# A change to a kernel

A Trainium2 kernel in Tile. Each change is traced through the code before it is run; then its result is given, and at the end why.

## The inputs

From the reference program:

~~~python
D_MODEL = 1024
BATCH = 1
SEQ = 512
DEPTH = 2
N_META = 16
D_MIX = D_MODEL
D_CONV = D_MIX // 2
CONV_WIDTH = 31
N_HEADS = 8
HEAD_DIM = 64
D_ATTN = N_HEADS * HEAD_DIM
N_IDX_HEADS = 8
IDX_DIM = 64
TOPK_MAX = 256
ROPE_THETA = 10000.0
Q_BLOCK = 64
POS_BLOCK = 128
LN_EPS = 1e-5
IDX_SCALE = IDX_DIM ** -0.5
IDX_W_SCALE = N_IDX_HEADS ** -0.5
DEEPNORM_ALPHA = (2.0 * DEPTH) ** 0.25
DEEPNORM_BETA = (8.0 * DEPTH) ** -0.25
IN_SIZES = [D_CONV, D_CONV, D_CONV, D_ATTN, D_ATTN, D_ATTN, D_ATTN,
            N_IDX_HEADS * IDX_DIM, IDX_DIM, N_IDX_HEADS]
D_IN = sum(IN_SIZES)
IN_SPLITS = [sum(IN_SIZES[:i + 1]) for i in range(len(IN_SIZES) - 1)]
DEPTH_2 = 1
ATT_HEADS = 8
ATT_KV_HEADS = 2
ATT_HEAD_DIM = 64
ATT_GROUP = ATT_HEADS // ATT_KV_HEADS
ATT_Q_DIM = ATT_HEADS * ATT_HEAD_DIM
ATT_KV_DIM = ATT_KV_HEADS * ATT_HEAD_DIM
WINDOW = 128
ATT_BLOCK = 128
ROPE_DIM = ATT_HEAD_DIM // 4
ROPE_THETA_2 = 500000.0
GLA_HEADS = 4
GLA_KEY_DIM = D_MODEL // 2
EPS = 1e-6
def setup_inputs(seed=0):
    out = dict(first_inputs(seed))
    for name, value in second_inputs(seed + 1).items():
        if name != "x":
            out[name + "_2"] = value
    return out
def setup_inputs(seed=0):
    import zlib
    import numpy as np
    out = dict(_drawn_inputs(seed))
    spreads = {}
    factors = {'conv_b': 8.0,
     'conv_ln_g': 8.0,
     'conv_ln_b': 8.0,
     'post_ln_g': 2.948,
     'post_ln_b': 2.848,
     'attn_sink_2': 64.0,
     'norm_ple_2': 10.952,
     'gla_gate_up_fwd_2': 4.27,
     'gla_gate_bias_fwd_2': 2.753,
     'gla_gate_up_bwd_2': 5.565,
     'gla_gate_bias_bwd_2': 2.76,
     'gla_norm_2': 4.999,
     'norm_ffn_2': 3.688}
    for name, (base, spread) in spreads.items():
        noise = np.random.default_rng([zlib.crc32(name.encode()), seed]).standard_normal(out[name].shape)
        drawn = base * np.exp(spread * noise) if base else spread * noise
        out[name] = __import__('jax').numpy.asarray(drawn.astype(out[name].dtype))
    for name, factor in factors.items():
        out[name] = (out[name] * factor).astype(out[name].dtype)
    return out
~~~

## The kernel

This version passes the check below. Parts that the changes do not touch are left out, as marked.

~~~python
import contextlib
import itertools
import math
import numpy as np
import concourse.bass as bass
import concourse.tile as tile
from concourse import mybir
F32 = mybir.dt.float32
F32R = mybir.dt.float32r
I32 = mybir.dt.int32
U32 = mybir.dt.uint32
BF16 = mybir.dt.bfloat16
# ... lines 13 to 15 left out
PSUM = bass.MemoryType.PSUM
DRAM = bass.MemoryType.DRAM
D = 1024
S = 512
NM = 16
L = S + NM
KT = D // 128
# ... lines 23 to 26 left out
BIG = 1e30
NEG_MARK = -3e38
WCOL = dict(a=0, g=512, zc=1024, q=1536, k=2048, v=2560, za=3072, qi=3584, kiwi=4096)
def constants():
# ... lines 31 to 38 left out
    fill = np.zeros((128, L), f)
    fill[:, L - 128:] = np.where(c <= p, 0.0, -BIG)
    base = np.eye(128, dtype=f)
    c1 = np.concatenate([cosT, sinT, fill, fill - f(BIG)], 1)
# ... lines 43 to 52 left out
    same = (p // 64) == (c // 64)
    tri_f = np.where(same & (p <= c), 1.0 / 16, 0).astype(f)
    tri_b = np.where(same & (p >= c), 1.0 / 16, 0).astype(f)
    after = np.where(p > c, 1, 0).astype(f)
    wm = np.concatenate([np.where(c >= p, 0, -BIG), np.zeros((128, 128)), np.where(c <= p, 0, -BIG)], 1)
    c2 = np.concatenate([perm, tri_f, tri_b, after, wm, invc[:, None], sgn[:, None]], 1)
    c3 = np.concatenate([np.tile(np.arange(512), (128, 1)), 128 * np.arange(4)[None, :] + p], 1)
    return dict(c_base=base.astype(f), c_1=np.ascontiguousarray(c1, dtype=f), c_2=np.ascontiguousarray(c2, dtype=f),
                c_3=np.ascontiguousarray(c3, dtype=f))
class Net:
    def __init__(self, tc, I, out, dbg=None, upto=99):
# ... lines 64 to 71 stand in the diff
        self.pos = 0
    def levels(self, *names):
        base = max([self.tc.cur_priority] + list(getattr(self, "prio", {}).values()))
        self.prio = {n: base + 20000 * k for k, n in enumerate(names)}
        self.cur = None
    @contextlib.contextmanager
    def lvl(self, name):
        old = self.cur
        self.go(name)
        yield
        self.go(old)
    def go(self, name):
        if self.cur is not None:
            self.prio[self.cur] = self.tc.cur_priority
        self.tc.cur_priority = self.prio[name]
        self.cur = name
    def sb(self, shape, name, tag=None, bufs=None, dt=F32):
        kw = {}
        if bufs is not None:
            kw["bufs"] = bufs
        return self.pool.tile(shape, dt, name=name, tag=tag or name, **kw)
    def ps(self, shape, name="s", tag="s", bufs=4):
        return self.psum.tile(shape, F32, name=name, tag=tag, bufs=bufs)
    def dump(self, name, ap):
        if self.dbg is not None and name in self.dbg:
            self.nc.sync.dma_start(self.dbg[name], ap)
    def bg(self, n):
        for _ in range(min(n, len(self.bgq) - self.pos)):
# ... lines 100 to 102 left out
    def load_w(self, w2d, c0, n, kt=KT, half=False):
        with self.lvl("w"):
            raw = self.sb([128, kt, n], "raw", bufs=3)
            wv = w2d.rearrange("(t p) c -> p t c", p=128)[:, :, c0:c0 + n]
            if half:
                self.nc.sync.dma_start(raw[:, 0:kt // 2], wv[:, kt // 2:])
                self.nc.sync.dma_start(raw[:, kt // 2:], wv[:, 0:kt // 2])
            else:
                self.nc.sync.dma_start(raw, wv)
        return raw
    def split_w(self, raw_view, kt=KT, m=128):
        nc = self.nc
        with self.lvl("w"):
            wh = self.sb([128, kt, m], "wh", bufs=3, dt=F32R)
            wl = self.sb([128, kt, m], "wl", bufs=3, dt=F32R)
            nc.scalar.copy(wh, raw_view)
            nc.vector.tensor_sub(wl, raw_view, wh.bitcast(F32))
        return wh, wl
    def proj(self, w, m, x, kt, segs):
        nc = self.nc
        wh, wl = w
        xh, xl = x
        n = segs[0][1] - segs[0][0]
        ps = self.ps([128, len(segs), 512], "pp", "pp", 2)
# ... lines 127 to 133 left out
    def proj_tiles(self, w2d, c0, ncol, x, kt, segs, half=False):
        for cc in range(0, ncol, 256):
            n = min(256, ncol - cc)
            raw = self.load_w(w2d, c0 + cc, n, kt, half)
# ... lines 138 to 140 left out
    def hilo(self, hi, lo, src):
        self.nc.scalar.copy(hi, src)
        self.nc.vector.tensor_sub(lo, src, hi.bitcast(F32))
    def transposes_to(self, xh, xl, col, src, rows=128):
        nc = self.nc
        for g in range(2):
            ps = self.ps([128, 4, 128], "tp")
# ... lines 148 to 152 left out
    def rope(self, ps, out, cos, sin, rows=128):
# ... lines 154 to 165 left out
        nc.scalar.activation(tmp, x, AF.Tanh, scale=0.5)
# ... lines 167 to 172 left out
    def layer(self, l):
        nc, I = self.nc, self.I
# ... lines 175 to 177 left out
        T = L - q0
# ... lines 179 to 206 left out
        cv = self.sb([128, 4, T], "cv")
# ... lines 208 to 214 left out
        def p_ag(c):
            self.go("ag")
            ps = []
            for n in ("a", "g"):
                raw = self.load_w(w_in, WCOL[n] + 128 * c, 128)
                ps.append(self.proj(self.split_w(raw), 128, hT, KT, fsegs))
            th = self.sb([128, L], "th", "rl", 3)
# ... lines 222 to 229 left out
        def p_idx():
            self.go("idx")
            raw = self.load_w(w_in, WCOL["kiwi"], 72)
# ... lines 233 to 243 left out
            for e, ps in self.proj_tiles(w_in, WCOL["qi"], 512, hT, KT, ((NM, L),)):
                self.rope(ps, qiT[:, e, :], C[:, NM:], SN[:, NM:])
        accs = [self.sb([128, NM + 128 * (i + 1) + 4], "acc", f"acc{i}") for i in range(4)]
        def scores(i):
# ... lines 248 to 263 left out
            for x0 in range(0, 4, hb):
# ... lines 265 to 269 left out
                for p in range(2):
                    rl = self.sb([128, hb, mw], "rl", bufs=3)
# ... lines 272 to 280 left out
        def topk(i):
# ... lines 282 to 296 left out
        qk = self.sb([128, 2, 4, L], "qk")
        qT, kT = qk[:, 0], qk[:, 1]
        v = self.sb([128, 4, 512], "v")
        vM = self.sb([NM, 512], "vM")
# ... lines 301 to 316 left out
                pt = self.ps([128, 4, 128], "tp")
# ... lines 318 to 328 left out
        def attn_meta():
            sm = self.sb([NM, 8, NM], "smm", "up")
# ... lines 331 to 338 left out
            mx = self.sb([NM, 8], "mxm")
# ... lines 340 to 357 left out
        def attn(i):
# ... lines 359 to 369 left out
            mx = self.sb([128, 2, 4], "mx", bufs=2)
# ... lines 371 to 378 left out
            def pv(p, x0, sm):
                pt = self.ps([128, 4, 128], "tp")
# ... lines 381 to 384 left out
                pT = self.sb([128, 4, 128], "pT", bufs=4)
# ... lines 386 to 393 left out
            for x0 in range(0, 4, hb):
# ... lines 395 to 401 left out
                for p in range(2):
                    xs = slice(x0, x0 + hb)
                    sm = big[:, 2 * ((x0 // hb) % 2) + p, :hb * mw].rearrange("p (x k) -> p x k", x=hb)
# ... lines 405 to 426 left out
            for p in range(2):
                pt = self.ps([128, 4, 128], "tp")
                for x in range(4):
                    nc.tensor.transpose(pt[:NM, x, :], smm[:, p, x, :], self.ident)
                pT = self.sb([128, 4, 128], "pT", bufs=4)
# ... lines 432 to 441 left out
        szc = self.sb([128, 4, T], "szc")
# ... lines 443 to 449 left out
                tmp = self.sb([128, T], "th", "rl", 3)
                self.silu2(seg(sza[:, e, :]), ps, seg(tmp))
        def p_zc():
            self.go("rest")
            for e, ps in self.proj_tiles(w_in, WCOL["zc"], 512, hT, KT, qsegs):
                tmp = self.sb([128, T], "th", "rl", 3)
                self.silu2(seg(szc[:, e, :]), ps, seg(tmp))
        phases = dict(ag0=lambda: p_ag(0), ag1=lambda: p_ag(1), ag2=lambda: p_ag(2), ag3=lambda: p_ag(3), idx=p_idx, sc=p_scores, topk=p_topk, k=p_k, q=p_q, v=p_v, att=p_att, za=p_za, zc=p_zc)
        for n in self.seq:
            phases[n]()
        self.go("tail")
# ... lines 461 to 466 left out
        for t in range(nt):
            ps = self.ps([128, 512], "tp")
            for c in range(4):
                nc.tensor.transpose(ps[:tw, c * 128:(c + 1) * 128], cv[:, c, t * tw:(t + 1) * tw], self.ident)
            x = self.sb([128, 512], "xct", "pT" if t < 4 else "rl", 4 if t < 4 else 3)
            nc.scalar.copy(x[:tw], ps[:tw])
            nc.vector.bn_stats(cst[:tw, t, :], ps[:tw])
            nc.vector.bn_aggr(cmv[:tw, t, :], cst[:tw, t, :])
            xt.append(x)
# ... lines 476 to 480 left out
        for c in range(4):
            pr = self.ps([128, ns, 512], "pp", "pp", 2)[:, :, :T // ns]
            for t in range(nt):
                nc.tensor.transpose(pr[:, t // per, (t % per) * tw:(t % per + 1) * tw], xt[t][:tw, c * 128:(c + 1) * 128],
                                    self.ident[:tw, :tw])
            nc.scalar.activation(seg(cv[:, c, :]), pr, AF.Identity, scale=cvec[:, c, 32:33], bias=cvec[:, c, 33:34])
            th = self.sb([128, T], "th", "rl", 3)
            self.silu2(cv[:, c, :], cv[:, c, :], th)
            nc.vector.scalar_tensor_tensor(cv[:, c, :], cv[:, c, :], 0.25, szc[:, c, :], op0=ALU.mult, op1=ALU.mult)
        yc = [self.sb([128, 4, T], n, t, dt=F32R) for n, t in (("ych", "u"), ("ycl", "szc"))]
        for c in range(4):
            self.hilo(yc[0][:, c, :], yc[1][:, c, :], cv[:, c, :])
        ya = [self.sb([128, 4, T], n, "sm", 2, dt=F32R) for n in ("yah", "yal")]
        for col, r, src in rows_out:
            pt = self.ps([128, 4, 128], "tp")
            for k in range(4):
                nc.tensor.transpose(pt[:, k, :r], src[:r, k * 128:(k + 1) * 128], self.ident[:r, :r])
            yt = self.sb([128, 4, 128], "yt", "pT", 4)
# ... lines 499 to 504 stand in the diff
            zM = self.sb([NM, D], "zM")
            stM = self.sb([NM, 8, 6], "stM", "up")
        for e, ps in self.proj_tiles(w_out, 0, D, y, KT, fsegs if q0 == 0 else ((0, S),), half=True):
            ot = self.sb([128, T], "ot", "rl", 3)
            for k in range(2):
                nc.vector.scalar_tensor_tensor(seg(ot), seg(hT[k][:, e, q0:].bitcast(F32)), ALPHA, ps if k == 0 else seg(ot),
                                               op0=ALU.mult, op1=ALU.add)
            ec = slice(e * 128, (e + 1) * 128)
            pt = self.ps([128, 4, 128], "tp")
            for i in range(4):
                c0 = NM - q0 + 128 * i
                nc.tensor.transpose(pt[:, i, :], ot[:, c0:c0 + 128], self.ident)
            nc.scalar.copy(z[:, :, ec], pt)
            for i in range(4):
                nc.vector.bn_stats(st[:, i, e, :], z[:, i, ec])
            if l == 0:
                pm = self.ps([NM, 128], "pm")
                nc.tensor.transpose(pm, ot[:, 0:NM], self.ident)
                nc.scalar.copy(zM[:, ec], pm)
                nc.vector.bn_stats(stM[:, e, :], zM[:, ec])
# ... lines 525 to 533 left out
        if l == 0:
            nc.vector.tensor_scalar(zM, zM, sc[:NM, 4, 0:1], sc[:NM, 4, 1:2], op0=ALU.mult, op1=ALU.add)
        for i in range(4):
            if i % 2 == 0:
                nc.vector.tensor_scalar(z[:, i, :], z[:, i, :], sc[:, i, 0:1], sc[:, i, 1:2], op0=ALU.mult, op1=ALU.add)
            else:
                nc.scalar.activation(z[:, i, :], z[:, i, :], AF.Identity, scale=sc[:, i, 0:1], bias=sc[:, i, 1:2])
        if l == 0:
# ... lines 542 to 545 left out
            for e in range(KT):
                nc.tensor.transpose(pm[:, e, :], zM[:, e * 128:(e + 1) * 128], self.ident[:NM, :NM])
            tm = self.sb([128, KT, NM], "tm", "rl", 3)
            nc.vector.tensor_tensor(tm, pm, gv[:, :, None].to_broadcast([128, KT, NM]), op=ALU.mult)
            nc.vector.tensor_tensor(tm, tm, bv[:, :, None].to_broadcast([128, KT, NM]), op=ALU.add)
            self.hilo(nh[:, :, 0:NM], nl[:, :, 0:NM], tm)
            for e in range(KT):
                pt = self.ps([128, 4, 128], "tp")
                for i in range(4):
                    nc.tensor.transpose(pt[:, i, :], z[:, i, e * 128:(e + 1) * 128], self.ident)
                ptf = pt.rearrange("p a b -> p (a b)")
                nc.scalar.activation(nh[:, e, NM:], ptf, AF.Identity, scale=gv[:, e:e + 1], bias=bv[:, e:e + 1])
                tt = self.sb([128, S], "tt", "rl", 3)
# ... lines 559 to 564 stand in the diff
        nc.scalar.activation(dst, src, AF.Square, accum_out=ss)
        nc.vector.tensor_scalar(ss, ss, 1.0 / D, 1e-6, op0=ALU.mult, op1=ALU.add)
        nc.scalar.activation(ss, ss, AF.Sqrt)
        nc.vector.reciprocal(ss, ss)
        nc.vector.scalar_tensor_tensor(dst, src, ss, gain, op0=ALU.mult, op1=ALU.mult)
    def to_tokens(self, ps, evac):
        nc = self.nc
        t = self.sb([128, S], "tt", "rl", 3)
        nc.scalar.copy(t, ps[:, 0, :])
        pt = self.ps([128, 4, 128], "tp")
        for i in range(4):
            nc.tensor.transpose(pt[:, i, :], t[:, 128 * i:128 * (i + 1)], self.ident)
        evac(pt)
    def rope2_tables(self):
# ... lines 579 to 581 left out
        pi = self.sb([128, S], "pi", "rl", 3, dt=I32)
        nc.sync.dma_start(pi, self.bcast(self.I["positions_2"], 128))
        ang = self.sb([128, S], "ang", "pT", 4)
        nc.vector.tensor_copy(ang, pi)
        nc.vector.tensor_scalar(ang, ang, inv, None, op0=ALU.mult)
        k = self.sb([128, S], "kk", "pT", 4)
        magic = 1.5 * 2.0 ** 23
        nc.vector.tensor_scalar(k, ang, 1.0 / (2 * math.pi), magic, op0=ALU.mult, op1=ALU.add)
        nc.vector.tensor_scalar(k, k, magic, None, op0=ALU.subtract)
        c_1 = 6.28125
        c_2 = float(np.float32(np.round((2 * math.pi - c_1) * 2 ** 20) / 2 ** 20))
        c_3 = 2 * math.pi - c_1 - c_2
# ... lines 594 to 600 left out
        nc.vector.tensor_scalar(ang, ang, math.pi / 2, None, op0=ALU.add)
        nc.vector.tensor_scalar(k, ang, math.pi, -2 * math.pi, op0=ALU.is_gt, op1=ALU.mult)
# ... lines 603 to 605 left out
    def rope2(self, ps, out):
        nc = self.nc
        t = self.sb([128, S], "tt", "rl", 3)
        nc.scalar.copy(t, ps[:, 0, :])
        pr = self.ps([128, S], "prot")
        nc.tensor.matmul(pr, self.c2[:, 0:128], t, start=True, stop=True)
        t1 = self.sb([128, S], "t1", "rl", 3)
# ... lines 613 to 615 left out
    def window_attn(self, n):
# ... lines 617 to 624 left out
        mx = self.sb([128, 2, 4], "mx", bufs=2)
        nm = self.sb([128, 2, 4], "mi", bufs=2)
        ssum = self.sb([128, 8], "ssum", bufs=2)
        sms = [self.sb([128, 4, w], "sm", bufs=2) for _ in range(2)]
# ... lines 629 to 652 left out
        for p in range(2):
            for j in range(b0, b1 + 1):
                pt = self.ps([128, 4, 128], "tp")
                for x in range(4):
                    nc.tensor.transpose(pt[:, x, :], sms[p][:, x, 128 * (j - b0):128 * (j - b0 + 1)], self.ident)
                pT = self.sb([128, 4, 128], "pT", bufs=4)
# ... lines 659 to 663 left out
        ya = self.sb([128, 8, 64], "ya", "ya", 2)
        nc.vector.tensor_tensor(ya, po, ssum[:, :, None].to_broadcast([128, 8, 64]), op=ALU.mult)
        pt = self.ps([128, 4, 128], "tp")
# ... lines 667 to 676 left out
        for _ in range(n):
            next(g, None)
    def gla_fwd(self, i):
        nc = self.nc
        tri = (self.c2[:, 128:256], self.c2[:, 256:384])
        after = self.c2[:, 384:512]
# ... lines 683 to 694 left out
        for d in range(2):
            pb = self.ps([128, 4, 128], "pb")
# ... lines 697 to 739 left out
        po = self.ps([128, 2, 512], "pp", "pp", 2)
# ... lines 741 to 753 left out
    def gla_state(self, d, i, st, new, first):
        nc = self.nc
        pst = self.ps([128, 2, 512], "pp", "pp", 2)
# ... lines 757 to 759 left out
        for h in range(4):
            o = pst[:, h // 2, (h % 2) * 256:(h % 2) * 256 + 256]
            if first:
                nc.scalar.copy(st[:, new, h, :], o)
# ... lines 764 to 766 left out
    def gla_norm(self, i, o):
        nc = self.nc
        ss = self.sb([128, 4], "gss", bufs=2)
# ... lines 770 to 776 left out
        nc.vector.tensor_tensor(ov, ov, ss[:, :, None].to_broadcast([128, 4, 256]), op=ALU.mult)
        nc.sync.dma_start(self.onorm[128 * i:128 * (i + 1)], o)
    def gla_bwd(self):
        nc = self.nc
        sbk = self.sb([128, 2, 4, 256], "sb_", "qi")
        for i in (2, 1, 0):
            op = self.sb([128, 1024], "op", "ya", 2)
# ... lines 784 to 786 left out
            po = self.ps([128, 2, 512], "pp", "pp", 2)
# ... lines 788 to 793 left out
            yield
    def second_block(self):
        nc, I = self.nc, self.I
        w_in = I["w_in_2"][0]
        self.levels("w", "crit", "main", "fill")
        self.go("main")
        seg = ((0, S),)
        self.h1d = self.dram.tile([KT, 128, S], F32, name="h1d")
# ... lines 802 to 808 stand in the diff
        nc.scalar.dma_start(self.sink, self.bcast(I["attn_sink_2"], 128))
        gw = self.sb([16, 128], "gw", "rl", 3)
        for k, n in enumerate(("norm_mix_2", "norm_ffn_2")):
            nc.scalar.dma_start(gw[8 * k:8 * k + 8], I[n].rearrange("o (t p) -> (o t) p", p=128))
        pg = self.ps([128, 2, KT], "pgw")
        nc.tensor.transpose(pg.rearrange("p a b -> p (a b)"), gw, self.ident[:16, :16])
        self.gains = self.sb([128, 2, KT], "gains")
        nc.vector.tensor_copy(self.gains, pg)
        mean = self.sb([128, 1], "mean")
        nc.vector.memset(mean, 1.0 / D)
        h = [self.sb([128, 4, S], "h1", "sm", 2) for _ in range(2)]
        pss = self.ps([128, S], "pss")
        for e in range(KT):
            pt = self.ps([128, 4, 128], "tp")
            for i in range(4):
                nc.tensor.transpose(pt[:, i, :], self.z[:, i, e * 128:(e + 1) * 128], self.ident)
            he = h[e // 4][:, e % 4, :]
            nc.scalar.activation(he, pt.rearrange("p a b -> p (a b)"), AF.Identity, scale=self.lnv[:, 0, e:e + 1],
                                 bias=self.lnv[:, 1, e:e + 1])
            nc.sync.dma_start(self.h1d[e], he)
            sq = self.sb([128, S], "sq", "rl", 3)
            nc.vector.tensor_mul(sq, he, he)
            nc.tensor.matmul(pss, mean.to_broadcast([128, 128]), sq, start=(e == 0), stop=(e == KT - 1))
        rs = self.sb([128, S], "rs2", "pT", 4)
        self.rstd(rs, pss, 1e-6)
        xT = (self.sb([128, KT, S], "xTh", "xh", dt=F32R), self.sb([128, KT, S], "xTl", "xl", dt=F32R))
        for e in range(KT):
            he = h[e // 4][:, e % 4, :]
            nc.vector.scalar_tensor_tensor(he, he, self.gains[:, 0, e:e + 1], rs, op0=ALU.mult, op1=ALU.mult)
            self.hilo(xT[0][:, e, :], xT[1][:, e, :], he)
        self.rope2_tables()
        raw = self.load_w(w_in, 512, 256)
        self.k2 = self.sb([128, S], "k2", "kiT")
        self.v2 = self.sb([128, 4, 128], "v2", "vM")
        self.q2 = self.sb([128, 4, S], "q2", "qi")
        self.rope2(self.proj(self.split_w(raw[:, :, 0:128]), 128, xT, KT, seg), self.k2)
        self.to_tokens(self.proj(self.split_w(raw[:, :, 128:256]), 128, xT, KT, seg), lambda pt: nc.scalar.copy(self.v2, pt))
        wq = w_in[:, 0:512].rearrange("(t p) (k c) -> p t k c", p=128, k=2)
        for j in range(2):
            raw = self.sb([128, KT, 2, 128], "raw", bufs=3)
            for k in range(2):
                nc.sync.dma_start(raw[:, :, k, :], wq[:, :, k, 128 * j:128 * j + 128])
            for x in range(2):
                wh = self.sb([128, KT, 2, 64], "wh", bufs=3, dt=F32R)
                wl = self.sb([128, KT, 2, 64], "wl", bufs=3, dt=F32R)
                nc.scalar.copy(wh, raw[:, :, :, 64 * x:64 * x + 64])
                nc.vector.tensor_sub(wl, raw[:, :, :, 64 * x:64 * x + 64], wh.bitcast(F32))
                w = (wh.rearrange("p t k c -> p t (k c)"), wl.rearrange("p t k c -> p t (k c)"))
                self.rope2(self.proj(w, 128, xT, KT, seg), self.q2[:, 2 * j + x, :])
        self.at = self.sb([128, 2, 4, S], "at", "qk", dt=F32R)
        self.dump("q2", self.q2)
        self.dump("k2", self.k2)
        att = self.steps(*[self.window_attn(n) for n in range(4)])
        raw = self.sb([128, KT, 48], "raw", bufs=3)
# ... lines 863 to 866 left out
        ps = self.proj(self.split_w(raw, m=48), 48, xT, KT, seg)
# ... lines 868 to 876 left out
        for e, ps in self.proj_tiles(w_in, 1280, 512, xT, KT, seg):
# ... lines 878 to 880 left out
        for e, ps in self.proj_tiles(w_in, 1792, 1024, xT, KT, seg):
            def ev(pt, e=e):
                for k in range(2):
                    nc.scalar.copy(self.gv[k][:, :, e * 128:(e + 1) * 128], pt[:, 2 * k:2 * k + 2, :])
            self.to_tokens(ps, ev)
            self.pull(att, 4)
        self.gq = self.sb([128, 4, S], "gq", "u")
        for e, ps in self.proj_tiles(w_in, 768, 512, xT, KT, seg):
            nc.scalar.activation(self.gq[:, e, :], ps[:, 0, :], AF.Copy, scale=128 ** -0.5)
            self.pull(att, 4)
        self.pull(att, 1000)
        self.dump("at", self.at.bitcast(F32))
        self.dec, self.ke = {}, {}
        self.qsb = [self.sb([128, 2, 4, 3, 64], "qsb", "sm", 2) for _ in range(2)]
        self.sf = self.sb([128, 2, 4, 256], "sf", "qi")
        gla = self.steps(*[self.gla_fwd(i) for i in range(4)], self.gla_bwd())
        gnw = self.sb([8, 128], "gnw", "rl", 3)
        nc.scalar.dma_start(gnw, I["gla_norm_2"].rearrange("o (t p) -> (o t) p", p=128))
        pg = self.ps([128, 8], "pgn")
        nc.tensor.transpose(pg, gnw, self.ident[:8, :8])
        gn = self.sb([128, 8], "gn")
        nc.vector.tensor_scalar(gn, pg, 0.5, None, op0=ALU.mult)
        at = (lambda t: self.at[:, 0, t, :], lambda t: self.at[:, 1, t, :])
        ga = self.proj_tiles(w_in, 3872, 1024, xT, KT, seg)
        ya = self.proj_tiles(I["w_branch_attn_2"][0], 0, 1024, at, 4, seg)
        self.pull(gla, 2)
        for e in range(8):
            _, pg = next(ga)
            th = self.sb([128, S], "th", "rl", 3)
            nc.scalar.activation(th, pg[:, 0, :], AF.Tanh, scale=0.5)
            _, py = next(ya)
            nc.vector.scalar_tensor_tensor(th, th, 1.0, py[:, 0, :], op0=ALU.add, op1=ALU.mult)
            nc.sync.dma_start(self.m1d[e], th)
            self.pull(gla, 2)
        self.pull(gla, 1000)
        yg = [[self.sb([128, 4, S], "yg", t, dt=F32R) for t in ts] for ts in (("u", "cv"), ("szc", "qi"))]
        for e, ps in self.proj_tiles(w_in, 2816, 1024, xT, KT, seg):
            ot = self.sb([128, 4, 128], "ot", "pT", 4)
            nc.sync.dma_start(ot, self.onorm.rearrange("(i p) d -> p i d", p=128)[:, :, e * 128:(e + 1) * 128])
            th = self.sb([128, S], "th", "rl", 3)
            sg = self.sb([128, S], "sg", "rl", 3)
            self.silu2(sg, ps[:, 0, :], th)
            pt = self.ps([128, 4, 128], "tp")
            for i in range(4):
                nc.tensor.transpose(pt[:, i, :], ot[:, i, :], self.ident)
            yt = self.sb([128, S], "yt", "rl", 3)
            nc.vector.scalar_tensor_tensor(yt, pt.rearrange("p i t -> p (i t)"), gn[:, e:e + 1], sg, op0=ALU.mult, op1=ALU.mult)
            self.hilo(yg[0][e // 4][:, e % 4, :], yg[1][e // 4][:, e % 4, :], yt)
        ygx = (lambda t: yg[0][t // 4][:, t % 4, :], lambda t: yg[1][t // 4][:, t % 4, :])
        for k in range(2):
            self.dump(f"yg{k}", yg[k][0].bitcast(F32))
        mh = self.sb([128, KT, S], "mh", "qk", dt=F32R)
        ml = [self.sb([128, 4, S], "ml", "sm", 2, dt=F32R) for _ in range(2)]
        ga = self.proj_tiles(w_in, 4896, 1024, xT, KT, seg)
        ya = self.proj_tiles(I["w_branch_gla_2"][0], 0, 1024, ygx, KT, seg)
        for e in range(8):
            m1 = self.sb([128, S], "m1", "pT", 4)
            nc.sync.dma_start(m1, self.m1d[e])
            _, pg = next(ga)
            th = self.sb([128, S], "th", "rl", 3)
            nc.scalar.activation(th, pg[:, 0, :], AF.Tanh, scale=0.5)
            _, py = next(ya)
            nc.vector.scalar_tensor_tensor(th, th, 1.0, py[:, 0, :], op0=ALU.add, op1=ALU.mult)
            nc.vector.tensor_add(th, th, m1)
            nc.scalar.activation(mh[:, e, :], th, AF.Copy, scale=0.5)
            nc.vector.scalar_tensor_tensor(ml[e // 4][:, e % 4, :], th, 0.5, mh[:, e, :].bitcast(F32), op0=ALU.mult, op1=ALU.subtract)
        mx = (lambda t: mh[:, t, :], lambda t: ml[t // 4][:, t % 4, :])
        self.experts(mx)
    def experts(self, mx):
        nc, I = self.nc, self.I
        NE, CAP = 16, 2 * S // 16
        wr = self.sb([128, KT, NE], "wr", "up")
        nc.scalar.dma_start(wr, I["w_router_2"][0].rearrange("(t p) e -> p t e", p=128))
        nc.vector.tensor_tensor(wr, wr, self.gains[:, 1, :, None].to_broadcast([128, KT, NE]), op=ALU.mult)
# ... lines 955 to 963 stand in the diff
            r = self.sb([128, S], "res", "pT", 4)
            nc.sync.dma_start(r, self.h1d[e])
            nc.vector.tensor_add(r, r, ps[:, 0, :])
            nc.tensor.matmul(pl, wr[:, e, :], r, start=(e == 0), stop=(e == KT - 1))
# ... lines 968 to 974 stand in the diff
        if self.upto < 3:
            return
        self.go("crit")
        lt = self.sb([NE, S], "lt", "acc2")
        nc.scalar.copy(lt, pl)
        mv = self.sb([128, 4, 2], "mv2")
        for i in range(4):
            nc.vector.bn_aggr(mv[:, i, :], st[:, i])
        r2 = self.sb([128, 4], "r2")
        nc.vector.tensor_mul(r2, mv[:, :, 0], mv[:, :, 0])
        nc.vector.tensor_add(r2, r2, mv[:, :, 1])
        self.rstd(r2, r2, 1e-6)
        pl = self.ps([128, 4, NE], "plog")
        for i in range(4):
            nc.tensor.transpose(pl[:, i, :], lt[:, 128 * i:128 * (i + 1)], self.ident[:NE, :NE])
        af = self.sb([128, 4, NE], "af", "taps")
        am = self.sb([128, 4], "am")
        nc.vector.tensor_tensor(af, pl, r2[:, :, None].to_broadcast([128, 4, NE]), op=ALU.mult)
        nc.vector.tensor_reduce(am, af, axis=AX.X, op=ALU.max)
        nc.vector.tensor_tensor(af, af, am[:, :, None].to_broadcast([128, 4, NE]), op=ALU.subtract)
        nc.scalar.activation(af, af, AF.Exp)
        nc.vector.tensor_reduce(am, af, axis=AX.X, op=ALU.add)
        nc.vector.reciprocal(am, am)
        nc.vector.tensor_tensor(af, af, am[:, :, None].to_broadcast([128, 4, NE]), op=ALU.mult)
# ... lines 999 to 1005 stand in the diff
        idx = self.sb([NE, CAP], "idx", "cvec", dt=U32)
        idf = self.sb([NE, 2, CAP], "idf", "acc0")
        for r in range(CAP // 8):
            v8 = vals[:, 0, 8 * r:8 * r + 8]
            nc.vector.max(v8, affT)
            nc.vector.max_index(idx[:, 8 * r:8 * r + 8], v8, affT)
            if r < CAP // 8 - 1:
                nc.vector.match_replace(affT, v8, affT, -1.0)
        nc.vector.tensor_copy(idf[:, 0, :], idx)
        nc.vector.tensor_copy(idf[:, 1, :], idx)
        nc.vector.tensor_scalar(vals[:, 1, :], vals[:, 0, :], 0.5, None, op0=ALU.mult)
        nc.vector.tensor_copy(vals[:, 0, :], vals[:, 1, :])
        self.dump("idx", idf[:, 0, :])
        self.dump("vals", vals[:, 0, :])
        pc = self.ps([128, 2, NE], "pcol")
        nc.tensor.transpose(pc[:, 0, :], idf.rearrange("p a b -> p (a b)"), self.ident[:NE, :NE])
        nc.tensor.transpose(pc[:, 1, :], vals.rearrange("p a b -> p (a b)"), self.ident[:NE, :NE])
        col = self.sb([128, 2, NE], "col")
        nc.vector.tensor_copy(col, pc)
# ... lines 1025 to 1090 stand in the diff
            xf = self.sb([128, len(NAT_T), 128], "xf", ("acc1", "acc2")[j % 2])
            for g in range(2):
                pt = self.ps([128, 4, 128], "tp")
                for k in range(4):
                    e = 4 * g + k
                    nc.tensor.transpose(pt[:, k, :], st["xr"][:, e * 128:(e + 1) * 128], self.ident)
                ptv = pt.rearrange("p t (e c) -> p t e c", e=2)
                self.hilo(xg[:, 4 * g:4 * g + 4, :, 0, :], xg[:, 4 * g:4 * g + 4, :, 1, :], ptv)
                for n, t in enumerate(NAT_T):
                    if t // 4 == g:
                        nc.scalar.copy(xf[:, n, :], pt[:, t % 4, :])
            xgs[j], xfs[j] = xg, xf
        def post_gate(e, ps):
            gl = self.sb([64, D], "glo", "cv")
            nc.scalar.copy(v2(gl), ps[64:128])
            nc.vector.tensor_add(v2(gl), v2(gl), ps[0:64])
            gates[e] = gl
        def post_silu(e):
            th = self.sb([64, D], "th", "zM")
            self.silu2(gates[e], gates[e], th)
        def post_up(e, ps):
            ul = self.sb([64, D], "ulo", "zM")
            nc.scalar.copy(v2(ul), ps[64:128])
            nc.vector.tensor_add(v2(ul), v2(ul), ps[0:64])
            gl = gates.pop(e)
            nc.vector.tensor_mul(gl, gl, ul)
            ph = self.ps([128, KT, 64], "phid")
            for t in range(KT):
                nc.tensor.transpose(ph[:, t, :], gl[:, t * 128:(t + 1) * 128], self.ident[:64, :64])
            hid = self.sb([128, KT, 2, 64], "hid", "ya", 2, dt=F32R)
            self.hilo(hid[:, :, 0, :], hid[:, :, 1, :], ph)
            hf = self.sb([128, len(NAT_T), 64], "hf", "rm", 2)
            for n, t in enumerate(NAT_T):
                nc.scalar.copy(hf[:, n, :], ph[:, t, :])
            hids[e], hfs[e] = hid, hf
        def post_down(e, ps):
            q = e % 2
            if q == 0:
                Ys[e // 2] = (self.sb([128, 2, 2, 512], "Yh", "c1", dt=F32R),
                              [self.sb([128, 512], "Yl", "pT", 4, dt=F32R) for _ in range(2)])
            Yh, Yl = Ys[e // 2]
            nc.scalar.activation(Yh[:, q], ps, AF.Copy, scale=col[:, 1, e:e + 1])
            for s in range(2):
                nc.vector.scalar_tensor_tensor(Yl[s][64 * q:64 * q + 64], ps[0:64, s, :], col[0:64, 1, e:e + 1],
                                               Yh[0:64, q, s, :].bitcast(F32), op0=ALU.mult, op1=ALU.subtract)
        ohts = {}
        def scat_init(j):
            ohts[j] = []
            for cidx in (col[:, 0, 2 * j:2 * j + 1], col[:, 0, 2 * j + 1:2 * j + 2], pcolp[:, j:j + 1]):
                t = self.sb([128, S], "oht", "rl", 3, dt=F32R)
                nc.vector.tensor_scalar(t, iota, cidx, None, op0=ALU.is_equal)
                ohts[j].append(t)
        def scat(j, i, s):
            Yh, Yl = Ys[j]
            ps = self.ps([128, 512], "psc")
            for k, (a, b) in enumerate(zip(ohts[j], (Yh[:, 0, s], Yh[:, 1, s], Yl[s]))):
# ... lines 1147 to 1150 left out
        for e in range(1, NE):
            streams += [("g", e), ("d", e - 1), ("u", e)]
        streams.append(("d", NE - 1))
        start = {st: 8 * k for k, st in enumerate(streams)}
        for j in range(NE // 2):
            st = {}
            at_step(max(start["g", 2 * j] - 22, 0), gather_rows, j, st)
            at_step(max(start["g", 2 * j] - 18, 0), gather_cols, j, st)
        step = 0
        names = {"g": "w_exp_gate_2", "u": "w_exp_up_2", "d": "w_exp_down_2"}
        def run_tasks(k):
            while True:
                due = sorted(t for t in tasks if t[0] <= k)
                if not due:
# ... lines 1165 to 1173 stand in the diff
            wv = I[names[kind]][0, e].rearrange("(t p) f -> p t f", p=128)
            ps = None
            for t in range(KT):
                run_tasks(step + (3 if kind == "d" and e not in hids else 0))
                if t % 2 == 0:
                    raw = chunk(wv[:, t:t + 2, :])
                if ps is None:
                    ps = self.ps([128, 2, 512], "pp", "pp", 2)
                if t in NAT[kind]:
                    n = NAT_T.index(t)
                    lhs = hfs[e][:, n, :] if kind == "d" else xfs[e // 2][:, n, 64 * (e % 2):64 * (e % 2) + 64]
                    for s in range(2):
                        nc.tensor.matmul(ps[0:64, s, :], lhs, raw[:, t % 2, s * 512:(s + 1) * 512], start=False, stop=False)
                else:
                    wh = self.sb([128, D], "wh", bufs=3, dt=F32R)
                    wl = self.sb([128, D], "wl", bufs=3, dt=F32R)
                    self.hilo(wh, wl, raw[:, t % 2, :])
                    lhs = (hids[e][:, t] if kind == "d" else xgs[e // 2][:, t, e % 2]).rearrange("p k c -> p (k c)")
                    for pi, w in enumerate((wh, wl)):
                        for s in range(2):
                            nc.tensor.matmul(ps[:, s, :], lhs, w[:, s * 512:(s + 1) * 512],
                                             start=(t == 0 and pi == 0), stop=(t == KT - 1 and pi == 1))
# ... lines 1196 to 1208 left out
        wv = I["w_ple_gate_2"][0].rearrange("(t p) f -> p t f", p=128)
        wp = []
        for t in range(0, KT, 2):
            raw = chunk(wv[:, t:t + 2, :])
            two = {0: "qk", 2: "xl"}.get(t)
            if two:
                both = self.sb([128, 2, 2, D], "wp", two, dt=F32R)
            for k in range(2):
                w = both[:, k] if two else self.sb([128, 2, D], "wp", ("v", "cv", "sm", "sm")[t + k - 4], 2 if t == 6 else 1, dt=F32R)
                self.hilo(w[:, 0], w[:, 1], raw[:, k, :])
# ... lines 1219 to 1251 stand in the diff
        self.hT = (self.sb([128, KT, L], "hTh", "xh", dt=F32R), self.sb([128, KT, L], "hTl", "xl", dt=F32R))
    def first_block(self):
        nc, I = self.nc, self.I
        self.ident = self.sb([128, 128], "base")
        nc.sync.dma_start(self.ident, I["c_base"])
        z = self.sb([128, 4, D], "z", "qk")
        zM = self.sb([NM, D], "zM")
        nc.sync.dma_start(zM, I["meta_tokens"])
        for i in range(4):
            nc.sync.dma_start(z[:, i, :], I["x"][0, 128 * i:128 * (i + 1), :])
        self.c1 = self.sb([128, 4, L], "c1")
        nc.scalar.dma_start(self.c1, I["c_1"].rearrange("p (a b) -> p a b", a=4))
        self.new_hT()
        self.transposes_to(*self.hT, 0, zM, NM)
        for i in range(4):
            self.transposes_to(*self.hT, NM + 128 * i, z[:, i, :])
        for l in range(2):
            self.cur = None
            self.layer(l)
    def build(self):
        tc = self.tc
        with tc.tile_pool(name="sb", bufs=1) as self.pool, tc.tile_pool(name="ps", bufs=1, space=PSUM) as self.psum, \
                tc.tile_pool(name="dr", bufs=1, space=DRAM) as self.dram:
# ... lines 1275 to 1277 left out
def kernel(**inputs):
# ... lines 1279 to 1282 left out
    arrays, I = {}, {}
    for name, a in list(inputs.items()) + list(constants().items()):
        a = np.ascontiguousarray(a)
        arrays[f"in_{name}"] = a
        I[name] = nc.dram_tensor(f"in_{name}", a.shape, mybir.dt.from_np(a.dtype), kind="ExternalInput").ap()
    out = nc.dram_tensor("out_0", (1, S, D), F32, kind="ExternalOutput").ap()
    with _tile.TileContext(nc) as tc:
        Net(tc, I, out).build()
    r = _run(nc, [arrays], core_ids=[0])
    return r.results[0]["out_0"]
~~~

## The check

Each version is built for the chip and then run in the instruction-level simulator with its race detector on. The run must end, and the outputs must be finite and agree with the reference within bounds. A version can fail by a data race, a semaphore race, a deadlock, NaN or inf, wrong values, a read of memory that it has not written, or a refusal by the build. The simulator fills memory that was never written with NaN and refuses most reads of bytes that still belong to an earlier tile. Tile gives a tile its slot at its first write; tiles of one tag take their slots in the order in which the code first writes them, while other ready work may be reordered; a deadlock over slots is found when the kernel is built. The race detector takes semaphore waits and drains, with what follows from them, as order. Queue order serves between TensorE's matmuls and transposes, except in the row-tile case below; on another engine it does not order a compute instruction's write after an earlier compute instruction's read, whatever the distance. It also counts as data races, when nothing orders them, two engines on one PSUM bank and 32-partition quadrant, reads included; two matmuls from different row tiles of one tiling mode into one bank and quadrant; and two Pool instructions in which different Q7 cores both read or both write the same 16 partitions, the cores being counted from each operand's start partition. A wait on an engine's compute instruction covers its earlier compute instructions. Most reads of SBUF or PSUM bytes last written under another tensor's name are refused, padding included.

## Change 1, to the kernel above

~~~diff
--- before.py
+++ after.py
@@ -64,8 +64,8 @@
         self.tc, self.nc, self.I, self.out, self.dbg = tc, tc.nc, I, out, dbg
         self.upto = upto
         self.bgq = []
-        self.order = ("w", "idx", "tail", "att", "proj", "ag", "topk", "rest", "conv")
-        self.early = ("cv", "sm", "raw", "u", "raw", "szc", "raw", "qi")
+        self.order = ("w", "idx", "tail", "att", "proj", "ag", "topk", "rest", "conv", "fill")
+        self.early = ("cv", "sm", "raw", "u", "raw", "szc", "raw", "qi", "qk")
         self.tseq = (1, 2, 3, 0)
         self.seq = ("idx", "sc", "k", "q", "v", "topk", "ag0", "ag1", "ag2", "ag3", "att", "za", "zc")
         self.cur = None
@@ -499,6 +499,8 @@
             nc.vector.tensor_mul(yt[:, :, :r], pt[:, :, :r], sza[:, :, col:col + r])
             self.hilo(ya[0][:, :, col:col + r], ya[1][:, :, col:col + r], yt[:, :, :r])
         y = tuple((lambda t, k=k: ya[k][:, t, :] if t < 4 else yc[k][:, t - 4, :]) for k in range(2))
+        if l == 1:
+            self.embedding_product()
         z = self.sb([128, 4, D], "z", "qk")
         st = self.sb([128, 4, 8, 6], "st")
         if l == 0:
@@ -559,6 +561,35 @@
                 nc.vector.tensor_scalar(tt, ptf, gv[:, e:e + 1], bv[:, e:e + 1], op0=ALU.mult, op1=ALU.add)
                 nc.vector.tensor_sub(nl[:, e, NM:], tt, nh[:, e, NM:].bitcast(F32))
         self.z, self.lnv = z, lnv
+    def embedding_product(self):
+        nc, I = self.nc, self.I
+        old = self.cur
+        self.go("fill")
+        self.pled = self.dram.tile([S, D], F32, name="pled")
+        pt_ = self.sb([128, 4, 256], "ptok", "zM")
+        nc.scalar.dma_start(pt_, I["p_2"][0, 0].rearrange("(i p) d -> p i d", p=128))
+        pT = self.sb([128, 2, 2, S], "pTT", "v", dt=F32R)
+        for t in range(2):
+            ps = self.ps([128, 4, 128], "tp")
+            for i in range(4):
+                nc.tensor.transpose(ps[:, i, :], pt_[:, i, t * 128:(t + 1) * 128], self.ident)
+            self.hilo(pT[:, 0, t, :], pT[:, 1, t, :], ps.rearrange("p a b -> p (a b)"))
+        raw = self.load_w(I["w_ple_2"][0], 0, D, 2)
+        w = [self.sb([128, 2, D], "wple", t, dt=F32R) for t in ("cv", "qi")]
+        for t in range(2):
+            self.hilo(w[t][:, 0], w[t][:, 1], raw[:, t, :])
+        for i in range(4):
+            tk = slice(128 * i, 128 * (i + 1))
+            for s in range(2):
+                ps = self.ps([128, 512], "pple")
+                for t in range(2):
+                    for pi, (a, b) in enumerate(((0, 0), (0, 1), (1, 0))):
+                        nc.tensor.matmul(ps, pT[:, a, t, tk], w[t][:, b, s * 512:(s + 1) * 512], start=(t == 0 and pi == 0),
+                                         stop=(t == 1 and pi == 2))
+                pe = self.sb([128, 512], "pe", "rl", 3)
+                nc.scalar.copy(pe, ps)
+                nc.sync.dma_start(self.pled[tk, s * 512:(s + 1) * 512], pe)
+        self.go(old)
     def rms(self, dst, src, gain):
         nc = self.nc
         ss = self.sb([128, 1], "ss", bufs=2)
@@ -802,7 +833,6 @@
         self.m1d = self.dram.tile([8, 128, S], F32, name="m1d")
         self.opart = [self.dram.tile([128, D], F32, name=f"opart{i}") for i in range(3)]
         self.onorm = self.dram.tile([S, D], F32, name="onorm")
-        self.pled = self.dram.tile([S, D], F32, name="pled")
         self.c2 = self.sb([128, 898], "c2", "c1")
         nc.scalar.dma_start(self.c2, I["c_2"])
         self.sink = self.sb([128, 8], "sink")
@@ -955,9 +985,12 @@
         c3 = self.sb([128, 516], "c3", "kiT")
         nc.scalar.dma_start(c3, I["c_3"])
         iota, tokid = c3[:, 0:512], c3[:, 512:516]
-        g2 = self.sb([128, D], "g2", "zM")
-        nc.scalar.dma_start(g2, self.bcast(I["norm_ffn_2"], 128))
+        g2 = [self.sb([128, 512], "g2", t) for t in ("vM", "acc3")]
+        for s in range(2):
+            nc.scalar.dma_start(g2[s], self.bcast(I["norm_ffn_2"][:, s * 512:(s + 1) * 512], 128))
         z = self.sb([128, 4, D], "z1", "xh")
+        zh = self.sb([128, 2, 4, 512], "zh", "xl", dt=F32R)
+        zl = [self.sb([128, 4, 512], "zl", t, dt=F32R) for t in ("c1", "v")]
         pl = self.ps([NE, S], "plog")
         st = self.sb([128, 4, 8, 6], "st")
         for e, ps in self.proj_tiles(I["w_out_2"][0], 0, D, mx, KT, ((0, S),)):
@@ -968,7 +1001,9 @@
             pt = self.ps([128, 4, 128], "tp")
             for i in range(4):
                 nc.tensor.transpose(pt[:, i, :], r[:, 128 * i:128 * (i + 1)], self.ident)
-            nc.scalar.copy(z[:, :, e * 128:(e + 1) * 128], pt)
+            ec, hc = slice(e * 128, (e + 1) * 128), (slice(None), slice(None), slice(e % 4 * 128, (e % 4 + 1) * 128))
+            nc.scalar.copy(z[:, :, ec], pt)
+            self.hilo(zh[:, e // 4][hc], zl[e // 4][hc], pt)
             for i in range(4):
                 nc.vector.bn_stats(st[:, i, e, :], pt[:, i, :])
         self.dump("b2h1", z)
@@ -999,7 +1034,7 @@
         pa = self.ps([NE, 4, 128], "paff")
         for i in range(4):
             nc.tensor.transpose(pa[:, i, :], af[:, i, :], self.ident)
-        affT = self.sb([NE, S], "affT", "acc3")
+        affT = self.sb([NE, S], "affT", "rl", 3)
         nc.vector.tensor_copy(affT, pa.rearrange("p a b -> p (a b)"))
         self.dump("affT", affT)
         vals = self.sb([NE, 2, CAP], "vals", "rm", 2)
@@ -1025,66 +1060,38 @@
         pcolp = self.sb([128, NE // 2], "colp")
         nc.vector.tensor_copy(pcolp[0:64], col[0:64, 0, 0::2])
         nc.vector.tensor_copy(pcolp[64:128], col[64:128, 0, 1::2])
-        pb = self.ps([128, 2, 512], "pp", "pp", 2)
-        for e in range(NE):
-            nc.tensor.matmul(pb[:, e // 8, (e % 8) * 64:(e % 8) * 64 + 64], self.ident[0:NE, e:e + 1].to_broadcast([NE, 128]),
-                             idf[:, 0, :], start=True, stop=True)
-        idxb = self.sb([128, NE * CAP], "idxb", "v")
-        nc.scalar.copy(idxb.rearrange("p (a b) -> p a b", a=2), pb)
-        self.go("main")
-        xn = [self.sb([128, 4, D], n, t, dt=F32R) for n, t in (("xnh", "xl"), ("xnl", "qk"))]
-        for i in range(4):
-            x = self.sb([128, D], "xn", "ya", 2)
-            nc.vector.scalar_tensor_tensor(x, z[:, i, :], r2[:, i:i + 1], g2, op0=ALU.mult, op1=ALU.mult)
-            self.hilo(xn[0][:, i, :], xn[1][:, i, :], x)
-        self.go("fill")
-        pt_ = self.sb([128, 4, 256], "ptok", "cv")
-        nc.scalar.dma_start(pt_, I["p_2"][0, 0].rearrange("(i p) d -> p i d", p=128))
-        pT = self.sb([128, 2, 2, S], "pTT", "c1", dt=F32R)
-        for t in range(2):
-            ps = self.ps([128, 4, 128], "tp")
-            for i in range(4):
-                nc.tensor.transpose(ps[:, i, :], pt_[:, i, t * 128:(t + 1) * 128], self.ident)
-            self.hilo(pT[:, 0, t, :], pT[:, 1, t, :], ps.rearrange("p a b -> p (a b)"))
-        raw = self.load_w(I["w_ple_2"][0], 0, D, 2)
-        w = []
-        for t in range(2):
-            wh = self.sb([128, D], "wh", bufs=3, dt=F32R)
-            wl = self.sb([128, D], "wl", bufs=3, dt=F32R)
-            self.hilo(wh, wl, raw[:, t, :])
-            w.append((wh, wl))
-        for i in range(4):
-            tk = slice(128 * i, 128 * (i + 1))
-            ps = self.ps([128, 2, 512], "pp", "pp", 2)
-            for t in range(2):
-                for pi, (a, b) in enumerate(((0, 0), (0, 1), (1, 0))):
-                    for s in range(2):
-                        nc.tensor.matmul(ps[:, s, :], pT[:, a, t, tk], w[t][b][:, s * 512:(s + 1) * 512],
-                                         start=(t == 0 and pi == 0), stop=(t == 1 and pi == 2))
-            pe = self.sb([128, D], "pe", "ya", 2)
-            nc.scalar.copy(pe.rearrange("p (a b) -> p a b", a=2), ps)
-            nc.sync.dma_start(self.pled[tk], pe)
         self.go("main")
         NAT = {"g": (2, 5), "u": (2, 5), "d": (2, 5)}
         NAT_T = (2, 5)
         v2 = lambda t: t.rearrange("p (a b) -> p a b", a=2)
         xgs, xfs, hids, hfs, gates, Ys = {}, {}, {}, {}, {}, {}
         tasks, order = [], itertools.count()
-        ctags = itertools.chain(self.early, itertools.cycle(("raw", "u", "raw", "szc", "raw", "qi")))
+        ctags = itertools.chain(self.early, itertools.cycle(("raw", "u", "raw", "szc", "raw", "qi", "qk")))
+        late = []
         def at_step(k, f, *args):
             tasks.append((k, next(order), f, args))
         def gather_rows(j, st):
+            pb = self.ps([128, 128], "pidb")
+            for k in range(2):
+                e = 2 * j + k
+                nc.tensor.matmul(pb[:, 64 * k:64 * k + 64], self.ident[0:NE, e:e + 1].to_broadcast([NE, 128]), idf[:, 0, :],
+                                 start=True, stop=True)
             oh = self.sb([128, 4, 128], "oh", "up", dt=F32R)
             for i in range(4):
-                nc.vector.tensor_scalar(oh[:, i, :], idxb[:, j * 128:(j + 1) * 128], tokid[:, i:i + 1], None, op0=ALU.is_equal)
+                nc.vector.tensor_scalar(oh[:, i, :], pb, tokid[:, i:i + 1], None, op0=ALU.is_equal)
+            pr = self.ps([128, 1], "pidb")
+            for i in range(4):
+                nc.tensor.matmul(pr, oh[:, i, :].bitcast(F32), r2[:, i:i + 1], start=(i == 0), stop=(i == 3))
+            rg = self.sb([128, 1], "rg", bufs=2)
+            nc.vector.tensor_copy(rg, pr)
             xr = self.sb([128, D], "xr", "ya", 2)
             for s in range(2):
                 ps = self.ps([128, 512], "pgat")
                 for i in range(4):
                     for k in range(2):
-                        nc.tensor.matmul(ps, oh[:, i, :], xn[k][:, i, s * 512:(s + 1) * 512], start=(i == 0 and k == 0),
+                        nc.tensor.matmul(ps, oh[:, i, :], (zh[:, s], zl[s])[k][:, i, :], start=(i == 0 and k == 0),
                                          stop=(i == 3 and k == 1))
-                nc.scalar.copy(xr[:, s * 512:(s + 1) * 512], ps)
+                nc.vector.scalar_tensor_tensor(xr[:, s * 512:(s + 1) * 512], ps, rg, g2[s], op0=ALU.mult, op1=ALU.mult)
             st["xr"] = xr
         def gather_cols(j, st):
             xg = self.sb([128, KT, 2, 2, CAP], "xg", "sm", 2, dt=F32R)
@@ -1165,9 +1172,17 @@
                     return
                 tasks.remove(due[0])
                 due[0][2](*due[0][3])
+        def slot():
+            if late:
+                return late.pop()
+            tag = next(ctags)
+            if tag == "qk":
+                both = self.sb([128, 2, 2, D], "rawe", tag)
+                late.append(both[:, 1])
+                return both[:, 0]
+            return self.sb([128, 2, D], "rawe", tag, {"raw": 3, "sm": 2}.get(tag, 1))
         def chunk(src):
-            tag = next(ctags)
-            raw = self.sb([128, 2, D], "rawe", tag, {"raw": 3, "sm": 2}.get(tag, 1))
+            raw = slot()
             nc.sync.dma_start(raw, src)
             return raw
         for kind, e in streams:
@@ -1219,33 +1234,43 @@
                 wp.append(w)
         run_tasks(10 ** 9)
         self.dump("b2h2", z)
-        g3 = self.sb([128, D], "g3", "c1")
+        gg = slot()
+        g3, g4 = gg[:, 0, :], gg[:, 1, :]
+        gf = I["norm_final_2"]
         nc.scalar.dma_start(g3, self.bcast(I["norm_ple_2"], 128))
+        nc.scalar.dma_start(g4, bass.AP(tensor=gf.tensor, offset=gf.offset, ap=[[0, 128], [1, D]]))
         pes = []
         for i in range(0, 4, 2):
             pes.append(chunk(self.pled[128 * i:128 * (i + 2)].rearrange("(i p) d -> p i d", p=128)))
-        g4 = self.sb([128, D], "g4", "zM")
-        gf = I["norm_final_2"]
-        nc.scalar.dma_start(g4, bass.AP(tensor=gf.tensor, offset=gf.offset, ap=[[0, 128], [1, D]]))
-        for i in range(4):
-            zi, pe = z[:, i, :], pes[i // 2][:, i % 2, :]
+        xs = []
+        def gate_in(i):
             x = self.sb([128, D], "xn", "ya", 2)
-            self.rms(x, zi, g3)
+            self.rms(x, z[:, i, :], g3)
             xh = self.sb([128, KT, 128], "xh", "wh", 3, dt=F32R)
             xl = self.sb([128, KT, 128], "xl", "wl", 3, dt=F32R)
             self.transposes_to(xh, xl, 0, x)
+            xs.append((xh, xl))
+        def gate_out(i):
+            zi, pe = z[:, i, :], pes[i // 2][:, i % 2, :]
+            xh, xl = xs[i]
             ps = self.ps([128, 2, 512], "pp", "pp", 2)
             for t in range(KT):
                 for pi, (a, w) in enumerate(((xh, 0), (xl, 0), (xh, 1))):
                     for k in range(2):
                         nc.tensor.matmul(ps[:, k, :], a[:, t, :], wp[t][:, w, k * 512:(k + 1) * 512], start=(t == 0 and pi == 0),
                                          stop=(t == KT - 1 and pi == 2))
-            th = self.sb([128, D], "th", "ya", 2)
+            th = self.sb([128, D], "th", "zM" if i % 2 else "c1")
             nc.scalar.activation(v2(th), ps, AF.Tanh, scale=0.5)
             nc.vector.scalar_tensor_tensor(pe, th, 1.0, pe, op0=ALU.add, op1=ALU.mult)
             nc.vector.scalar_tensor_tensor(zi, pe, 0.5, zi, op0=ALU.mult, op1=ALU.add)
             self.rms(pe, zi, g4)
             nc.sync.dma_start(self.out[0, 128 * i:128 * (i + 1), :], pe)
+        gate_in(0)
+        gate_in(1)
+        for i in range(4):
+            if i < 2:
+                gate_in(i + 2)
+            gate_out(i)
     def bcast(self, ap, n):
         return bass.AP(tensor=ap.tensor, offset=ap.offset, ap=[[0, n]] + [list(x) for x in ap.ap[1:]])
     def new_hT(self):
~~~

### Trace

1. The hunks in order.
 - `order` gains "fill"; `early` gains "qk".
 - `layer` calls `embedding_product()` when `l == 1`.
 - The new method uses tags zM, v, raw, cv, qi, rl and PSUM tag s, and writes `pled`. The second block's `pled` allocation goes.
 - In `experts`, g2 becomes two [128,512] tiles in vM and acc3. New `zh` [128,2,4,512] sits in xl, and two `zl` [128,4,512] sit in c1 and v.
 - The `w_out_2` loop also splits `pt` into zh and zl.
 - affT moves from acc3 to rl.
 - idxb, xn and the old embedding block go. `gather_rows` builds its one-hot from PSUM `pb`, gathers `r2` into `rg`, and reads zh, zl and g2.
 - `ctags` cycles through qk too, and `slot()` hands out qk in halves.
 - In the tail, g3 and g4 share a `slot()`, the loop is split into `gate_in` and `gate_out`, and `th` sits in zM or c1.

2. `embedding_product`: who holds its tags? It is called after `yc` and `ya` are written, so the readers of cv (transposes, `hilo`) stand before it in the code. Each `wple` is 2*1024*4 = 8192 bytes, and cv at T = 512 is 4*512*4 = 8192. `pTT` is 2*2*512*4 = 8192, as large as v. `ptok` is 4096 bytes, like zM's D floats. The matmul accumulates over t = 0,1 and three pairs: start at (0, 0), stop at (1, 2), six matmuls into a [128,512] bank of tag s. Every row block and half of `pled` is written before the chunk reads in the tail. This closes on `self.pled[tk, s * 512:(s + 1) * 512]`.

3. Level "fill": does `self.go("fill")` find a key in `self.prio`? The call of `levels` in `layer` is left out; "fill" was added to the `order` tuple, which shows what it is meant to feed. Nothing printed contradicts it.

4. zh and zl fill. For e = 0..3, `e // 4` is 0 and hc covers columns 0..511 in 128s; for e = 4..7 the same in half 1. After e = 7 all 512 columns of both halves are written. `zh[:, e // 4][hc]` is [128,4,128], the shape of `pt`. Both engines read PSUM one after the other under Tile. Sound.

5. The gather algebra: the old source was z * r2 * g2. Now z is gathered, then multiplied by `rg` (r2 gathered by the same one-hot) and by `g2[s]`. `pr` contracts over token partitions, with four matmuls, start at i = 0 and stop at i = 3. `scalar_tensor_tensor` has one PSUM tensor (`ps`); rg and g2 are in SBUF. The values agree.

6. Now lifetimes: `zl` is tagged "c1" and "v", one slot each, since no `bufs` is given. Its last reader is `(zh[:, s], zl[s])[k][:, i, :]` in `gather_rows`. That is queued once per pair by `at_step(max(start["g", 2 * j] - 22, 0), gather_rows, j, st)` for j = 0..7. So `zl[0]` holds c1 until `gather_rows(7)` has read it.

7. Who else writes c1 meanwhile? `post_down`, unchanged: `Ys[e // 2] = (self.sb([128, 2, 2, 512], "Yh", "c1", dt=F32R), ...`. Its first write is `nc.scalar.activation(Yh[:, q], ps, ...)` in `post_down(0)`. Before the change, c1's tile there was pTT, whose readers all finish with the embedding and do not depend on the experts. Now it is `zl[0]`.

8. Can `gather_rows(7)` run ahead of `post_down(0)`? The loop appends g, d, u for each e. The opening of `streams` is left out; with g0 and u0 in front the order is g0, u0, g1, d0, u1, g2, d1, u2, and the start steps are 0, 8, 16, 24, 32, 40, 48, 56. Then g14 is item 41, step 328, and `gather_rows(7)` is due at 306. `post_down(0)` is called hundreds of steps earlier. Code order alone does not forbid reordering, so the dependencies decide.

9. The PSUM ring: each stream item takes `self.ps([128, 2, 512], "pp", "pp", 2)`, two slots, first written in code order. d0's `ps` can only be released after `post_down(0)` reads it, and that read writes Yh, which waits for c1. One pp slot is thus held. u1 and g2 pass one by one through the other. d1's `ps` then takes it, and `post_down(1)` also writes `Yh[:, 1]` of the same Yh, so it cannot run either. Both pp slots are held; u2 gets none.

10. Does `gather_rows(7)` need u2 or later? `xr` is tagged "ya" with 2 slots, shared with `hid` ("ya", 2). Tiles of a tag are first written in code order. hid(2) comes from `post_up(2)`, which reads u2's `ps`. The xr of j = 7 stands after hid(2) in code, so its first write waits behind hid(2). The tag "up" for `oh` offers no way round, since the zl reads write `ps` for that same xr. The `pgat` PSUM tile is also tag s with four slots, each evacuated only into xr, so even the zl matmuls cannot all be issued early.

11. The cycle: Yh(0) waits for c1, held by `zl[0]`; `zl[0]` is freed after `gather_rows(7)`; that waits in ya order behind hid(2); hid(2) waits for u2's pp slot; both pp slots wait for `post_down(0)` and `post_down(1)`, which wait for Yh(0). No slot on it has a second way to be released, whatever the priorities.

12. Other places, briefly. `zl[1]` in v meets only wp at t = 4, after the streams, so it would be free. zh in xl meets wp at t = 2, also after them. qk in `ctags` follows mh, last read by the `w_out_2` loop; the halves are popped in order, and slot release follows the accessors of `both`. g2 in vM and acc3: affT left acc3. v2 in vM ends with attention. `th` in c1 in the tail comes after the last Yh. These close.

13. Weighing: the c1 cycle holds on every schedule and is met when the slots are allocated, before any value is computed. The forecast is a deadlock over slots, found at the build.

Verdict before the run: it deadlocks (chance of passing: 4 in 100).

### Result

The version deadlocked.

~~~text
DeadlockException: Deadlock detected!
Tile oht_12124 (needed by I-12125, InstTensorScalarPtr from kernel.py::1148) is waiting for a slot of tag 'rl' of pool 'sb' (bufs=3); all of that tag's slots are held by oht_11602, oht_11604, oht_11606.
Tile Yh_11383 (needed by I-11386, InstActivation from kernel.py::1139) is waiting for a slot of tag 'c1' of pool 'sb' (bufs=1); all of that tag's slots are held by zl_10538.
Tile pp_11578 (needed by I-11583, InstMatmult from kernel.py::1209) is waiting for a slot of tag 'pp' (without tag= or offset=, a tile's tag is its name) of pool 'ps' (bufs=2); all of that tag's slots are held by pp_11299, pp_11512.
Tile wh_11623 (needed by I-11625, InstTensorCopy from kernel.py::142) is waiting for a slot of tag 'wh' (without tag= or offset=, a tile's tag is its name) of pool 'sb' (bufs=3); all of that tag's slots are held by wh_11579, wh_11587, wh_11608.
Tile rawe_11841 (needed by I-11842, InstDMACopy from kernel.py::1186) is waiting for a slot of tag 'szc' of pool 'sb' (bufs=1); all of that tag's slots are held by rawe_11598.
Tile rawe_11856 (needed by I-11857, InstDMACopy from kernel.py::1186) is waiting for a slot of tag 'raw' of pool 'sb' (bufs=3); all of that tag's slots are held by rawe_11621, rawe_11771, rawe_11819.
Tile rawe_11868 (needed by I-11869, InstDMACopy from kernel.py::1186) is waiting for a slot of tag 'qi' of pool 'sb' (bufs=1); all of that tag's slots are held by rawe_11643.
Tile rawe_11886 (needed by I-11887, InstDMACopy from kernel.py::1186) is waiting for a slot of tag 'qk' of pool 'sb' (bufs=1); all of that tag's slots are held by rawe_11671.
Tile rawe_11934 (needed by I-11935, InstDMACopy from kernel.py::1186) is waiting for a slot of tag 'u' of pool 'sb' (bufs=1); all of that tag's slots are held by rawe_11801.
If the tiles on a line above must be live at the same time, raise bufs= for their tag or give some of them another tag.
  line 1314, in kernel: with _tile.TileContext(nc) as tc:
~~~

## Trying a fix

Steps 6 to 11 name it: zl_10538 holds c1, Yh_11383 waits, pp_11299 and pp_11512 block pp_11578. Giving `zl[0]` qi requires qi outside `ctags`. Step 12 overlooks a sibling: `wp` keeps qk through the tail while `slot()` may still deal qk; tail slots must exclude it.

~~~diff
--- before.py
+++ after.py
@@ -66,5 +66,5 @@
         self.bgq = []
         self.order = ("w", "idx", "tail", "att", "proj", "ag", "topk", "rest", "conv", "fill")
-        self.early = ("cv", "sm", "raw", "u", "raw", "szc", "raw", "qi", "qk")
+        self.early = ("cv", "sm", "raw", "u", "raw", "szc", "raw", "qk")
         self.tseq = (1, 2, 3, 0)
         self.seq = ("idx", "sc", "k", "q", "v", "topk", "ag0", "ag1", "ag2", "ag3", "att", "za", "zc")
@@ -991,5 +991,5 @@
         z = self.sb([128, 4, D], "z1", "xh")
         zh = self.sb([128, 2, 4, 512], "zh", "xl", dt=F32R)
-        zl = [self.sb([128, 4, 512], "zl", t, dt=F32R) for t in ("c1", "v")]
+        zl = [self.sb([128, 4, 512], "zl", t, dt=F32R) for t in ("qi", "v")]
         pl = self.ps([NE, S], "plog")
         st = self.sb([128, 4, 8, 6], "st")
@@ -1067,5 +1067,5 @@
         xgs, xfs, hids, hfs, gates, Ys = {}, {}, {}, {}, {}, {}
         tasks, order = [], itertools.count()
-        ctags = itertools.chain(self.early, itertools.cycle(("raw", "u", "raw", "szc", "raw", "qi", "qk")))
+        ctags = itertools.chain(self.early, itertools.cycle(("raw", "u", "raw", "szc", "raw", "qk")))
         late = []
         def at_step(k, f, *args):
@@ -1222,4 +1222,6 @@
                         for s in range(2):
                             at_step(step + 4 + 2 * i + s, scat, e // 2, i, s)
+        late.clear()
+        ctags = itertools.cycle(("raw", "u", "raw", "szc", "raw"))
         wv = I["w_ple_gate_2"][0].rearrange("(t p) f -> p t f", p=128)
         wp = []
~~~

The qi tag already holds 8192-byte tiles, and its `yg` readers finish before `zl[0]` is written. Yh then owns c1. The tail takes seven slots: four weight chunks, `gg` and two `pes`; the last three get raw, raw and u, which nothing later needs. qk goes to `wp` after its stream chunks are read. No space is added. Left-out lines or a later value fault remain the risk. Chance of passing: 83 in 100.

The patched version passed the check.

The run confirms that the slots can be allocated and the outputs agree, though not on a chip. The patch cures the deadlock: `zl[0]` no longer stands in the way of Yh. It gives up qi as a weight buffer and qk for chunks after the streams. That reset was not run without the other hunks; its slot count assumes that no left-out line calls `chunk`. By that count `late.clear()` finds an empty list.

## Why change 1 failed

The rule is Tile's: first writes of one tag follow code order, and a slot is freed only after its last access. Before the change the gather's low half `xnl` lay in qk, which no chunk used, and the c1 tile `pTT` did not wait on the experts.

A tile must not share a one-slot tag with the chunk that its first write reads; that is the rule behind the wait of `wp` for qk, which no run showed.

On a chip. The build stops while the instructions are being ordered, so no program exists and nothing reaches a chip.

The trace in hindsight. The forecast was right, and steps 6 to 11 decided it. Step 12 is false where it lets qk in `ctags` close. The streams are 48 items of four chunks, 192 in all, if g0 and u0 open them and no left-out line calls `chunk`. Counted from 0, `ctags` gives qk to chunks 8 and 9, then 16 and 17, and so on every eighth, so chunk 192, the first of `w_ple_gate_2`, is half of a `rawe` in qk. The `wp` tile for t = 0 is also tagged qk, and its first write reads that chunk, so it waits for a slot that is not freed until that very write has read it. With only qi taken out, by the same count, the cycle would bring qk to `gg` instead, which would wait for the last reader of that `wp` tile, a matmul in `gate_out` that needs `gate_in`'s read of `gg`.

Step 3 (the level key), step 8 (g0 and u0 in front) and the vM remark in step 12 rested on left-out lines. The message confirms the c1 and `pp` waits, and its id gaps agree with the order in step 8. The `ya` link in step 10 follows from code, not from the message. The qk line of the message is a `rawe` behind an earlier `rawe`, not the wait of `wp`; the patched version removes the latter by restarting `ctags` without qk before the `w_ple_gate_2` chunks.

To carry over. When a change gives a long-lived operand a single-slot tag, list every later first write to that tag; if one comes before the operand's last reader, check whether that reader is that write or depends on it, through data, PSUM or other slot rings.
